# A change to a kernel

A Trainium2 kernel in Tile. Each change is traced through the code before it is run; then its result is given, and at the end why.

## The inputs

From the reference program:

~~~python
D_MODEL = 1024
BATCH = 1
SEQ = 256
DEPTH = 4
N_MIXERS = 3
HEAD_DIM = 64
N_HEADS = 12
MIX_WIDTH = N_HEADS * HEAD_DIM
N_MEM = 256
N_MEM_HEADS = 4
MEM_WIDTH = N_MEM_HEADS * HEAD_DIM
ROPE_DIM = HEAD_DIM // 4
ROPE_THETA = 500000.0
POS_OFFSET_RANGE = 8192
IDX_HEADS = 8
IDX_DIM = 64
TOPK_MAX = 256
QBLOCK_A = 64
DIL_PAIRS = ((128, 1), (512, 4), (2048, 16))
B_GROUP_HEADS = 4
B_V_DIM = MIX_WIDTH // B_GROUP_HEADS
MOBA_BLOCK = 256
MOBA_TOPK = 3
QBLOCK_C = 16
D_FF = -(-8 * D_MODEL // (3 * 256)) * 256
ALPHA = (2 * DEPTH) ** 0.25
BETA = (8 * DEPTH) ** -0.25
LN_EPS = 1e-5
WIDTH_A = 3 * MIX_WIDTH + IDX_HEADS * IDX_DIM + IDX_HEADS + IDX_DIM + MEM_WIDTH
WIDTH_BC = 3 * MIX_WIDTH + MEM_WIDTH
DEPTH_2 = 2
RW_HEADS = 8
RW_HEAD = 64
RW_DIM = RW_HEADS * RW_HEAD
RW_LORA_W = 64
RW_LORA_A = 64
RW_LORA_G = 128
RW_SPLITS = [RW_DIM, 2 * RW_DIM, 3 * RW_DIM, 3 * RW_DIM + RW_LORA_W,
             3 * RW_DIM + RW_LORA_W + RW_LORA_A]
SG_GROUPS = 4
SG_CHUNK = 128
def setup_inputs(seed=0):
    out = dict(first_inputs(seed))
    for name, value in second_inputs(seed + 1).items():
        if name != "x":
            out[name + "_2"] = value
    return out
def setup_inputs(seed=0):
    import zlib
    import numpy as np
    out = dict(_drawn_inputs(seed))
    spreads = {}
    factors = {'mem_ln_g': 8.0,
     'mem_ln_b': 5.239,
     'idx_kn_g': 6.04,
     'idx_kn_b': 8.0,
     'rw_w2_2': 8.0,
     'rw_a0_2': 2.786,
     'rw_k_k_2': 6.945,
     'rw_k_a_2': 4.851,
     'rw_gn_g_2': 8.0,
     'rw_gn_b_2': 8.0,
     'sg_ln_g_2': 8.0,
     'sg_ln_b_2': 8.0,
     'mla_q_norm_2': 8.0,
     'mla_kv_norm_2': 8.0,
     'moe_b_group_2': 8.0,
     'moe_b_expert_2': 8.0}
    for name, (base, spread) in spreads.items():
        noise = np.random.default_rng([zlib.crc32(name.encode()), seed]).standard_normal(out[name].shape)
        drawn = base * np.exp(spread * noise) if base else spread * noise
        out[name] = jnp.asarray(drawn.astype(out[name].dtype))
    for name, factor in factors.items():
        out[name] = (out[name] * factor).astype(out[name].dtype)
    return out
~~~

## The kernel

This version passes the check below. Parts that the changes do not touch are left out, as marked.

~~~python
import itertools
import math
from contextlib import ExitStack, nullcontext
import numpy as np
import concourse.bass as bass
import concourse.tile as tile
from concourse import mybir
from concourse._compat import with_exitstack
from concourse.masks import make_identity
F32 = mybir.dt.float32
F32R = mybir.dt.float32r
I32 = mybir.dt.int32
U8 = mybir.dt.uint8
AF = mybir.ActivationFunctionType
OP = mybir.AluOpType
AX = mybir.AxisListType
PSUM = bass.MemoryType.PSUM
D = 1024
NT = 2
HD = 64
NEG = -1.0e30
SENT = -3.0e38
RSQRT_MAGIC = 1597463007.0
NRAW = 3
NW2 = 4
WCOLS = 512
NWT = 12
SPARE = 2
LO_EVERY = 2
class K:
    def __init__(self, ctx, tc):
        self.tc = tc
        nc = self.nc = tc.nc
        self.const = ctx.enter_context(tc.tile_pool(name="const", bufs=1))
        self.sb = ctx.enter_context(tc.tile_pool(name="sb", bufs=2))
        self.ps = ctx.enter_context(tc.tile_pool(name="ps", bufs=2, space=PSUM))
        self.load = {"act": 0.0, "dve": 0.0}
        self.lo_dve = False
        self.consts()
    def mm(self, shape=(128, 512)):
        return self.ps.tile(list(shape), F32, tag="mm", name="mm", bufs=4)
    def at(self, shape=(128, 512)):
        return self.ps.tile(list(shape), F32, tag="at", name="at", bufs=2)
    def tp(self, shape=(128, 512)):
        return self.ps.tile(list(shape), F32, tag="tp", name="tp", bufs=2)
    def w2(self, shape=(128, 512), dt=F32):
        return self.sb.tile(list(shape), dt, tag="w2", name="w2", bufs=NW2)
    def sm(self, n, dt=F32, tag="sm", bufs=8, pad=16, pool=None):
        return (pool or self.sb).tile([128, n], dt, tag=tag, name=tag, bufs=bufs, padded_shape=[128, pad])
    def consts(self):
        nc, c = self.nc, self.const
        self.ident = c.tile([128, 128], F32, name="ident")
        make_identity(nc, self.ident)
        self.cmask = c.tile([128, 256], F32, name="cmask")
        nc.vector.tensor_scalar(self.cmask, self.distance(), 0.0, NEG, op0=OP.is_lt, op1=OP.mult)
    def distance(self):
        dist = self.w2((128, 256))
        self.nc.gpsimd.iota(dist, pattern=[[-1, 256]], base=128, channel_multiplier=1,
                       allow_small_or_imprecise_dtypes=True)
        return dist
    def bcast_row(self, ap, n, tag, bufs, pool=None):
        t = (pool or self.sb).tile([128, n], F32, tag=tag, name=tag, bufs=bufs)
        self.nc.gpsimd.dma_start(out=t, in_=bass.AP(tensor=ap.tensor, offset=ap.offset, ap=[[0, 128], [1, n]]))
        return t
    def evac(self, out, in_, n=512, on=None):
        if on == "act" or on is None and self.load["act"] + 190 + 0.83 * n <= self.load["dve"] + 70 + 1.04 * n:
            self.load["act"] += 190 + 0.83 * n
            self.nc.scalar.activation(out=out, in_=in_, func=AF.Copy)
        else:
            self.load["dve"] += 70 + 1.04 * n
            self.nc.vector.tensor_copy(out=out, in_=in_)
# ... lines 72 to 91 left out
    def stats(self, x, n):
        nc = self.nc
        k = max(1, n // 512)
        st = self.sb.tile([128, k, 6], F32, tag="bst", name="bst", bufs=4, padded_shape=[128, 2, 6])
        for i in range(k):
            nc.vector.bn_stats(st[:, i, :], x[:, i * (n // k):(i + 1) * (n // k)])
        mv = self.sm(2, tag="mv", bufs=4, pad=4)
        nc.vector.bn_aggr(mv, st)
        return mv
    def xT(self):
        return (self.sb.tile([128, 8, 256], F32R, tag="xh", name="xh", bufs=2),
                self.sb.tile([128, 8, 256], F32R, tag="xl", name="xl", bufs=2))
    def pair(self, pool, tag):
        return [pool.tile([128, 8, 256], F32R, tag=tag + n, name=tag + n, bufs=1) for n in "hl"]
    def transposed(self, x, t, xT):
        hi, lo = xT
        ts = slice(t * 128, t * 128 + 128)
        for b in range(2):
            p = self.tp((128, 4, 128))
            for j in range(4):
                kc = 4 * b + j
                self.nc.tensor.transpose(p[:, j, :], x[:, kc * 128:(kc + 1) * 128], self.ident)
            self.split(hi[:, 4 * b:4 * b + 4, ts], lo[:, 4 * b:4 * b + 4, ts], p)
    def split(self, hi, lo, p):
        n = int(np.prod(p.shape[1:]))
        self.load["act"] += 190 + 0.83 * n
        self.load["dve"] += 70 + 1.04 * n
        self.nc.scalar.activation(out=hi, in_=p, func=AF.Copy)
        self.nc.vector.tensor_tensor(lo, p, hi.bitcast(F32), op=OP.subtract)
    def norm_affine(self, out, y, mv, g, b, eps, n=D):
        nc = self.nc
        rs = self.sm(1, tag="lnrs", bufs=4, pad=4)
        self.rsqrt(rs, mv[:, 1:2], eps)
        for i in range(2):
            s = slice(i * n // 2, (i + 1) * n // 2)
            src = y[i] if isinstance(y, list) else y[:, s]
            nc.vector.scalar_tensor_tensor(out[:, s], src, mv[:, 0:1], g[:, s], op0=OP.subtract, op1=OP.mult)
            last = nc.vector.scalar_tensor_tensor(out[:, s], out[:, s], rs, b[:, s], op0=OP.mult, op1=OP.add)
        return last
    def ln_stats(self):
        return self.sb.tile([128, 2, 6], F32, tag="bst", name="bst", bufs=4, padded_shape=[128, 2, 6])
    def ln_half(self, y, ps, alpha, i, st):
        s = slice(i * 512, i * 512 + 512)
        self.nc.vector.scalar_tensor_tensor(y[:, s], y[:, s], alpha, ps[i], op0=OP.mult, op1=OP.add)
        self.nc.vector.bn_stats(st[:, i, :], y[:, s])
    def ln_end(self, y, st, g, b, eps=1e-5, src=None):
        mv = self.sm(2, tag="mv", bufs=4, pad=4)
        self.nc.vector.bn_aggr(mv, st)
        self.load["dve"] += 5500
        return self.norm_affine(y, src or y, mv, g, b, eps)
    def post(self, xs, ps, alpha, g, b, xT=None):
        last = None
        for t in range(NT):
            with self.tc.issue_after(last.ins) if t else nullcontext():
                st = self.ln_stats()
                for i in range(2):
                    self.ln_half(xs[t], ps[t], alpha, i, st)
                last = self.ln_end(xs[t], st, g, b)
            if xT:
                self.transposed(xs[t], t, xT)
        return xs, xT
    def row_x(self):
        return self.sb.tile([128, D], F32, tag="x", name="x", bufs=2)
    def weight_rings(self, *rings):
        self.wslots = [p for p, n in rings for _ in range(n)]
        self.wcount = dict(rings)
        self.wnext = 0
    def wtiles(self):
        p = self.wslots[self.wnext % len(self.wslots)]
        self.wnext += 1
        return [p.tile([128, WCOLS], F32R, tag=tag, name=tag, bufs=self.wcount[p]) for tag in ("wh", "wl")]
    def lag(self, kcs, n):
        return min(kcs, max(1, (len(self.wslots) - SPARE) * WCOLS // n))
    def lagged(self, kcs, n):
        lag = self.lag(kcs, n)
        for k in range(kcs + lag):
            if k < kcs:
                yield 0, k
            if k >= lag:
                yield 1, k - lag
    def raw(self):
        return self.sb.tile([128, 2048], F32, tag="raw", name="raw", bufs=NRAW)
# ... lines 174 to 201 left out
    def mac(self, p, x, t, kc, w, cols, first, last):
        nc = self.nc
        a, b = cols
        hi, lo = w[a // WCOLS]
        a, b = a % WCOLS, a % WCOLS + b - a
        xh, xl = x[0][:, kc, t * 128:t * 128 + 128], x[1][:, kc, t * 128:t * 128 + 128]
        nc.tensor.matmul(p, xh, hi[:, a:b], start=first, stop=False)
        nc.tensor.matmul(p, xl, hi[:, a:b], start=False, stop=False)
        nc.tensor.matmul(p, xh, lo[:, a:b], start=False, stop=last)
# ... lines 211 to 239 left out
        at = lambda k: (k + first) % kcs
# ... lines 241 to 257 left out
ALPHA = 8.0 ** 0.25
D_FF = 2816
INV_A = [float(np.float32(500000.0) ** np.float32(-np.float32(i) / np.float32(8))) for i in range(8)]
SCALE = 0.125
A0 = (0, 512, 1024, 2048, 1536)
A1 = (0, 512, 1024, 1536)
MEM_T = [(3, 4), (2, 3), (2, 3)]
class First(K):
    def setup(self, A):
# ... lines 267 to 269 left out
        self.cmask2 = self.s1.tile([128, 256], F32, name="cmask2")
        nc.vector.tensor_scalar(self.cmask2, self.cmask, NEG, None, op0=OP.add)
        self.cs = c.tile([128, NT, 2, 8], F32, name="cs")
        inv = c.tile([128, 8], F32, name="inv")
# ... lines 274 to 284 left out
    def dilated_masks(self):
# ... lines 286 to 288 left out
        m1 = self.sk.tile([128, 256], F32, name="dm0")
# ... lines 290 to 293 left out
        for dil in (4, 16):
# ... lines 295 to 298 left out
            m = self.sk.tile([128, 256], F32, name=f"dm{dil}")
# ... lines 300 to 319 left out
    def rope(self, v, t):
        nc = self.nc
        h = v[:, :, 0:16].rearrange("p h (a d) -> p h a d", a=2)
        nh = v.shape[1]
        bc = lambda j: self.cs[:, t, j, None, None, :].to_broadcast([128, nh, 2, 8])
        a = self.s1.tile([128, 8, 2, 8], F32, tag="rope", name="ropea", bufs=4)[:, :nh]
        b = self.s1.tile([128, 8, 2, 8], F32, tag="rope", name="ropeb", bufs=4)[:, :nh]
        nc.vector.tensor_tensor(a, h, bc(0), op=OP.mult)
        nc.vector.tensor_tensor(b, h, bc(1), op=OP.mult)
        nc.vector.tensor_tensor(h[:, :, 0, :], a[:, :, 0, :], b[:, :, 1, :], op=OP.subtract)
        nc.vector.tensor_tensor(h[:, :, 1, :], a[:, :, 1, :], b[:, :, 0, :], op=OP.add)
    def big(self, shape, dt=F32):
        n = int(np.prod(shape[1:]))
        t = self.s1.tile([128, 5632], dt, tag="big", name="big", bufs=2)[:, :n]
        return t.rearrange("p (a b) -> p a b", b=shape[-1]) if len(shape) == 3 else t
    def qk_transposed(self, qkT, p, t, blocks, o0=0):
        for i in range(0, len(blocks), 4):
            bl = blocks[i:i + 4]
            tp = self.tp((128, 4, 128))
            for j, c0 in enumerate(bl):
                self.nc.tensor.transpose(tp[:, j, :], p[:, c0:c0 + 128], self.ident)
            self.evac(qkT[:, o0 + i:o0 + i + len(bl), t * 128:(t + 1) * 128], tp[:, :len(bl), :], len(bl) * 128)
    def softmax_T(self, t, heads, mask, W, scale=SCALE):
        nc = self.nc
        n = len(heads)
# ... lines 345 to 354 left out
        sums = self.sm(n, tag="asums", pad=4)
# ... lines 356 to 358 left out
        rs = self.sm(n, tag="ars", pad=4)
# ... lines 360 to 363 left out
    def prob_T(self, s, n, W):
        nc = self.nc
        nk = W // 128
        tp = self.tp((128, 4, 128))
        for j in range(n):
            for kt in range(nk):
                nc.tensor.transpose(tp[:, j * nk + kt, :], s[:, j, kt * 128:(kt + 1) * 128], self.ident)
        PT = self.pt_tile().rearrange("p (j w) -> p j w", w=128)
        nc.scalar.activation(out=PT[:, :n * nk, :], in_=tp[:, :n * nk, :], func=AF.Copy)
        return PT
    def attn_ring(self, ns=0, tiles=None):
        if tiles is None:
            self.s_tile = self.pt_tile = self.w2
        else:
            self.s_tile = itertools.cycle(tiles[:ns]).__next__
            self.pt_tile = itertools.cycle(tiles[ns:]).__next__
    def attn_plain(self, t, qkT, vt, mask, mixT):
        nc = self.nc
        W = 128 * (t + 1)
        nk = t + 1
        per = 512 // W
        oT = None
        for b0 in range(0, 12, 8):
            oT = self.mm((128, 4, 128))
            hmax = min(12, b0 + 8)
            for h0 in range(b0, hmax, 2 * per):
                for par in range(2):
                    hs = list(range(h0 + par, min(hmax, h0 + 2 * per), 2))
                    r = slice(64 * par, 64 * par + 64)
                    PT = self.softmax_T(t, [(qkT[r, h // 2, t * 128:(t + 1) * 128], qkT[r, 6 + h // 2, 0:W]) for h in hs],
# ... lines 394 to 401 left out
    def attn_dilated(self, t, qkT, vt, mixT):
        nc = self.nc
        W = 128 * (t + 1)
        masks = [m[:, 256 - W:256] if t == 0 else m for m in self.dmask]
        for h in range(4):
# ... lines 407 to 428 left out
            P = s[:, 0, :]
# ... lines 430 to 435 left out
            PT = self.pt_tile().rearrange("p (j w) -> p j w", w=128)
# ... lines 437 to 449 left out
    def attn_mem(self, t, qmT, mkT, mv, mixT):
        nc = self.nc
        oT = self.mm((128, 4, 128))
        for par in range(2):
# ... lines 454 to 457 left out
            P = self.s_tile()[:, :512].rearrange("p (j w) -> p j w", w=256)
            self.softmax_full(P, p, SCALE)
            PT = self.prob_T(P, 2, 256)
# ... lines 461 to 472 left out
        sums = self.sm(2, tag="asums", pad=4)
# ... lines 474 to 476 left out
        rs = self.sm(2, tag="ars", pad=4)
# ... lines 478 to 480 left out
    def mem_setup(self, ms):
        A = self.A
        g = self.bcast_row(A["mem_ln_g"], D, "gb", 2)
        b = self.bcast_row(A["mem_ln_b"], D, "gb", 2)
        self.memT = self.pair(self.s1, "mem")
        for t, m in enumerate(ms):
            mv = self.stats(m, D)
            self.norm_affine(m, m, mv, g, b, 1e-5)
            self.transposed(m, t, self.memT)
    def mem_kv(self, i):
        mkT = self.s1.tile([128, 2, 256], F32, tag="mkT", name="mkT", bufs=1)
        mv = self.s1.tile([128, 2, 256], F32, tag="mv", name="mv", bufs=1)
        def sink(chunk, ps):
            for t in range(2):
                k = self.w2((128, 256))
                self.evac(k, ps[t][:, 0:256], 256)
                self.evac(mv[:, t, :], ps[t][:, 256:512], 256)
                self.qk_transposed(mkT, k, t, [0, 128])
        self.proj(self.memT, self.A["w_mem_kv"][i], [[(0, 512)]], sink)
        return mkT, mv
    def layer(self, i, xs, xT):
        with self.tc.tile_pool(name=f"kind{i}", bufs=1) as self.sk:
            return self.layer_body(i, xs, xT)
    def layer_body(self, i, xs, xT):
        nc = self.nc
        QKV = [[[(a, min(a + 512, 2304))] for a in A0], [[(a, a + 512)] for a in A1], [[(a, a + 512)] for a in A1]]
        if i % 3 == 1:
            self.dilated_masks()
        A = self.A
# ... lines 510 to 521 left out
        mixT = self.xT()
        def heads(dst, ps, t, o0):
            c = self.w2()
            self.evac(c, ps[t])
            self.rope(c.rearrange("p (h d) -> p h d", d=64), t)
            self.qk_transposed(dst, c, t, [0, 128, 256, 384], o0)
# ... lines 528 to 591 left out
        for t in range(NT):
            W = 128 * (t + 1)
# ... lines 594 to 627 left out
        g2 = self.bcast_row(A["ln2_g"][i], D, "gb", 2)
# ... lines 629 to 632 left out
    def topk(self, t, smT, wi, amask):
        nc = self.nc
        W = 128 * (t + 1)
        per = 512 // W
        acc = self.sk.tile([128, 256], F32, tag="idx", name="idx", bufs=3)[:, :W]
        for hs in [range(a + par, a + 2 * per, 2) for a in range(0, 8, 2 * per) for par in range(2)]:
# ... lines 639 to 651 left out
        work = self.sk.tile([128, 256], F32, tag="idx", name="idx", bufs=3)[:, :W]
# ... lines 653 to 659 left out
        am = self.sk.tile([128, 256], F32, tag="am", name="am", bufs=2)[:, :W]
# ... lines 661 to 664 left out
    def run(self, depth=4):
        nc = self.nc
        A = self.A
# ... lines 668 to 678 left out
FIRST = ["x", "mem", "positions", "mem_ln_g", "mem_ln_b", "w_in_a", "idx_kn_g", "idx_kn_b", "w_in_b", "w_in_c",
         "w_mem_kv", "w_out", "ln1_g", "ln1_b", "w_gate_up", "w_down", "ln2_g", "ln2_b"]
DN = 4.0 ** 0.25
INV_M = [float(np.float32(10000.0) ** np.float32(-np.float32(i) / np.float32(16))) for i in range(16)]
GELU_C = math.sqrt(2.0 / math.pi)
DECAY = -0.5 * math.exp(-0.5)
NE = 32
SLOTS = 32
EG = 128 // SLOTS
NG = NE // EG
NMRAW = (4, 4)
NWP = 4
KEEP = 12
SIDE = (0, 2, 0, 0)
def interleave(*gens):
    gens = list(gens)
    while gens:
        gens = [g for g in gens if next(g, gens) is not gens]
class Second(First):
    def setup2(self, A):
# ... lines 699 to 703 left out
        self.slot = c.tile([128, SLOTS], F32, name="slot")
        nc.gpsimd.iota(self.slot, pattern=[[1, SLOTS]], base=0, channel_multiplier=0, allow_small_or_imprecise_dtypes=True)
        self.upper = c.tile([128, 128], F32, name="upper")
        nc.vector.tensor_scalar(self.upper, rel, 0.0, None, op0=OP.is_gt)
        self.dn_ident = c.tile([128, 128], F32, name="dnid")
        nc.vector.tensor_scalar(self.dn_ident, self.ident, DN, None, op0=OP.mult)
        self.ones = c.tile([128, 128], F32, name="ones")
        nc.vector.memset(self.ones, 1.0)
        self.cs2 = c.tile([128, NT, 2, 16], F32, name="cs2")
        inv = c.tile([128, 16], F32, name="inv2")
# ... lines 714 to 722 left out
    def mixer_masks(self, c):
        nc = self.nc
        m = c.tile([128, 2, 128], F32, name="rwmask")
# ... lines 726 to 731 left out
        self.lv0 = c.tile([128, 128], F32, name="lv0")
# ... lines 733 to 736 left out
        for mm in (2, 4, 8, 16, 32):
# ... lines 738 to 743 left out
            k = c.tile([128, 128], F32, name=f"lvm{mm}")
# ... lines 745 to 747 left out
        self.bd = c.tile([128, 128], F32, name="bd")
# ... lines 749 to 751 left out
        self.rst = c.tile([128, 256], F32, name="rst")
        nc.vector.memset(self.rst, 1.0)
        nc.vector.memset(self.rst[:, 0:256:64], 0.0)
    def mem2_setup(self):
        nc = self.nc
        self.mem2T = self.pair(self.xa, "mem")
        for t in range(2):
            m = self.raw()[:, 0:D]
            nc.sync.dma_start(out=m, in_=self.A2["mem"][0, t * 128:(t + 1) * 128, :])
            self.transposed(m, t, self.mem2T)
    def params_T(self):
        nc = self.nc
        A = self.A2
# ... lines 765 to 777 left out
        tp = self.tp((128, 512))
        nc.tensor.transpose(tp[:, :o], rows[:o, :], self.ident[:o, :o])
        cols = self.s2.tile([128, o], F32, name="pcols")
        nc.vector.tensor_copy(out=cols, in_=tp[:, :o])
        half = self.s2.tile([128, 8], F32, name="phalf")
        nc.vector.tensor_scalar(half, cols[:, 14:22], 0.5, None, op0=OP.mult)
        return cols, half
    def mixer_ab(self, xT, side):
        nc = self.nc
        A = self.A2
# ... lines 788 to 790 left out
        wa = self.s2.tile([128, 512], F32, name="wa")
        nc.gpsimd.dma_start(out=wa[0:64, :], in_=A["rw_w2"][0])
        nc.gpsimd.dma_start(out=wa[64:128, :], in_=A["rw_a2"][0])
        g2 = self.s2.tile([128, 512], F32, name="g2")
        nc.gpsimd.dma_start(out=g2, in_=A["rw_g2"][0])
        w = A["ab_w_in"][0]
        lor = self.s2.tile([128, 2, 256], F32, name="lor")
        def mix_sink(dst):
            def f(c0, p):
                c = self.w2((128, 2, 256))
                nc.scalar.activation(out=c, in_=p, func=AF.Copy)
                d = self.w2((128, 2, 256))
                nc.vector.tensor_tensor(d[:, :, 1:256], c[:, :, 0:255], p[:, :, 1:256], op=OP.subtract)
                nc.vector.tensor_scalar(d[:, :, 0:1], p[:, :, 0:1], -1.0, None, op0=OP.mult)
                for i in range(2):
                    j = c0 // 128 + i
                    nc.vector.scalar_tensor_tensor(dst[:, i, :], d[:, i, :], col("ab_mu", j), c[:, i, :],
                                                   op0=OP.mult, op1=OP.add)
            return f
# ... lines 810 to 815 left out
        sg = lor[:, 1, :]
        nc.scalar.activation(out=sg, in_=sg, func=AF.Tanh, scale=0.5)
        nc.vector.tensor_scalar(sg, sg, 1.0, 0.5, op0=OP.add, op1=OP.mult)
        gng = self.bcast_row(A["rw_gn_g"][0], 512, "gb", 2)
        gnb = self.bcast_row(A["rw_gn_b"][0], 512, "gb", 2)
        def project(hf):
            f0 = 256 * hf
            op = {n: self.s3.tile([128, 2, 256], F32, tag="op" + n, name="op" + n, bufs=2 if n == "r" else 1)
                  for n in "krv"}
            self.projT(xT, w, [512 + f0], mix_sink(op["k"]))
            self.projT(xT, w, [f0], mix_sink(op["r"]))
            self.projT(xT, w, [1024 + f0], mix_sink(op["v"]))
            return op
        def prepare(hf, op):
# ... lines 830 to 837 left out
            KK = self.s3.tile([128, 512], F32, tag="opb", name="opb", bufs=1).rearrange("p (i t) -> p i t", i=2)
            EP = self.s3.tile([128, 512], F32, tag="opa", name="opa", bufs=1).rearrange("p (i t) -> p i t", i=2)
            AA = self.w2((128, 2, 256))
# ... lines 841 to 853 left out
            CC = self.w2((128, 2, 256))
# ... lines 855 to 862 left out
            ecc = self.s2.tile([128, 2, 4], F32, tag="ecc", name="ecc", bufs=2)
# ... lines 864 to 866 left out
            for i in range(2):
                for t in range(NT):
                    nc.tensor.matmul(n2[:, i, t, :], sq[:, i, t * 128:(t + 1) * 128], self.bd[:, 0:128:64], start=True, stop=True)
            n2s = self.sm(8, tag="n2", pool=self.s2)
            nc.vector.tensor_copy(out=n2s, in_=n2.rearrange("p a b c -> p (a b c)"))
# ... lines 872 to 874 left out
            rnb = self.w2((128, 8, 64))
            nc.vector.tensor_copy(out=rnb, in_=rn[:, :, None].to_broadcast([128, 8, 64]))
            rnT = self.tp((128, 2, 256))
            for i in range(2):
                for t in range(NT):
                    q = 4 * i + 2 * t
                    nc.tensor.transpose(rnT[:, i, t * 128:(t + 1) * 128],
                                        rnb[:, q:q + 2, :].rearrange("p h d -> p (h d)"), self.ident)
            nc.vector.tensor_tensor(KK, KK, rnT, op=OP.mult)
            yield
            nc.vector.scalar_tensor_tensor(EP, KK, -1.0, EP, op0=OP.mult, op1=OP.mult)
            nc.vector.tensor_tensor(KK, KK, AA, op=OP.mult)
            nc.vector.tensor_tensor(KK, KK, enc, op=OP.mult)
            for i in range(2):
                j = 2 * hf + i
                nc.vector.tensor_scalar(AA[:, i, :], AA[:, i, :], 1.0, col("rw_k_a", j), op0=OP.subtract, op1=OP.mult)
            nc.vector.scalar_tensor_tensor(Kq, AA, 1.0, Kq, op0=OP.add, op1=OP.mult)
            RK = AA
# ... lines 893 to 896 left out
            nc.vector.tensor_tensor(R, R, ec, op=OP.mult)
            yield
            bp = self.at((128, 2, 2, 2))
            for i in range(2):
                for t in range(NT):
                    nc.tensor.matmul(bp[:, i, t, :], RK[:, i, t * 128:(t + 1) * 128], self.bd[:, 0:128:64], start=True, stop=True)
            bon = self.s2.tile([128, 8], F32, tag="bon", name="bon", bufs=2)
            nc.vector.tensor_copy(out=bon, in_=bp.rearrange("p a b c -> p (a b c)"))
            op.update(a=EP, b=KK, ecc=ecc, bon=bon)
        def chains(hf, op):
            return [self.rwkv_pair(2 * hf + i, *[op[n][:, i, :] for n in "abkrv"], op["ecc"][:, i, :],
                                   op["bon"][:, 4 * i:4 * i + 4], gng, gnb, sg, g2, mixT) for i in range(2)]
        def aside(n):
            for _ in itertools.islice(side, n):
                pass
        op0 = project(0)
        self.lo_dve = False
        aside(SIDE[0])
        interleave(prepare(0, op0))
# ... lines 916 to 926 left out
    def rwkv_pair(self, j, AT, BT, KT, RT, V, ecc, bon, gng, gnb, sg, g2, mixT):
        nc = self.nc
        mats = self.s2.tile([128, 4, 4, 128], F32, tag="mats", name="mats", bufs=2)
        for t in range(NT):
            ts = slice(t * 128, t * 128 + 128)
            for h in range(2):
                r = slice(64 * h, 64 * h + 64)
                p = self.at((128, 4, 128))
                for o, L in ((0, BT), (2, KT)):
                    nc.tensor.matmul(p[:, o, :], L[r, ts], AT[r, ts], start=True, stop=True)
                    nc.tensor.matmul(p[:, o + 1, :], L[r, ts], RT[r, ts], start=True, stop=True)
                nc.vector.tensor_tensor(mats[:, 2 * t + h, :, :].rearrange("p (a b) t -> p a b t", b=2),
                                        p.rearrange("p (a b) t -> p a b t", b=2),
                                        self.rwmask[:, None, :, :].to_broadcast([128, 2, 2, 128]), op=OP.mult)
                yield
        tk = self.s2.tile([128, NT, 3, 128], F32, tag="tk", name="tk", bufs=2)
        rh = self.s2.tile([128, NT, 2, 128], F32, tag="rh", name="rh", bufs=2)
        for t in range(NT):
            ts = slice(t * 128, t * 128 + 128)
            tp = self.tp((128, 4, 128))
            for i, src in enumerate((BT, KT, V, AT)):
                nc.tensor.transpose(tp[:, i, :], src[:, ts], self.ident)
            self.evac(tk[:, t, :, :], tp[:, 0:3, :], 384)
            self.evac(rh[:, t, :, 0:64], tp[:, 3, :].rearrange("p (h d) -> p h d", h=2), 128)
            yield
        LT = mats[:, :, 0, :]
        E = self.s2.tile([128, 4, 128], F32, tag="E", name="E", bufs=2)
        nc.vector.tensor_tensor(E, LT, self.lv0[:, None, :].to_broadcast([128, 4, 128]), op=OP.mult)
        nc.vector.tensor_tensor(E, E, self.ident[:, None, :].to_broadcast([128, 4, 128]), op=OP.add)
        Dm = self.s2.tile([128, 4, 128], F32, tag="D", name="D", bufs=2)
        def flip(dst, src):
            tp = self.tp((128, 4, 128))
            for q in range(4):
                nc.tensor.transpose(tp[:, q, :], src[:, q, :], self.ident)
            self.evac(dst, tp)
        flip(Dm, E)
        yield
        av = self.at((128, NT, 2, 128))
        for q in range(4):
            t, h = divmod(q, 2)
            nc.tensor.matmul(av[:, t, h, :], mats[:, q, 2, :], tk[:, t, 2, :], start=True, stop=True)
        for h in range(2):
            self.evac(rh[:, :, h, 64:128], av[:, :, h, 64 * h:64 * h + 64], 128)
        yield
        for m in (2, 4, 8, 16, 32):
            fp = self.at((128, 4, 128))
            for q in range(4):
                nc.tensor.matmul(fp[:, q, :], LT[:, q, :], Dm[:, q, :], start=True, stop=True)
            F = self.s2.tile([128, 512], F32, tag="F", name="F", bufs=2).rearrange("p (q c) -> p q c", q=4)
            nc.vector.tensor_tensor(F, fp, self.lvm[m][:, None, :].to_broadcast([128, 4, 128]), op=OP.mult)
            yield
            gp = self.at((128, 4, 128))
            for q in range(4):
                nc.tensor.matmul(gp[:, q, :], E[:, q, :], F[:, q, :], start=True, stop=True)
            nc.vector.tensor_tensor(Dm, Dm, gp, op=OP.add)
            yield
            flip(E, Dm)
            yield
        hgp = self.at((128, NT, 2, 2, 64))
        for q in range(4):
            nc.tensor.matmul(hgp[:, q // 2, :, q % 2, :], E[:, q, :], rh[:, q // 2, q % 2, :], start=True, stop=True)
        HG = self.s2.tile([128, 512], F32, tag="HG", name="HG", bufs=2).rearrange("p (t x h d) -> p t x h d", t=NT, x=2, h=2)
        self.evac(HG, hgp)
        yield
        qp = self.at((128, 256))
        for q in range(4):
            t, h = divmod(q, 2)
            nc.tensor.matmul(qp[64 * h:64 * h + 64, t * 128:(t + 1) * 128], HG[:, t, 0, h, :], mats[:, q, 1, :], start=True, stop=True)
        QT = self.s2.tile([128, 256], F32, tag="QT", name="QT", bufs=2)
        nc.vector.tensor_tensor(QT, qp, RT, op=OP.add)
        yield
        yp = self.at((128, NT, 128))
        first = True
        for q in range(4):
            t, h = divmod(q, 2)
            hs = slice(64 * h, 64 * h + 64)
            nc.tensor.matmul(yp[:, t, hs], mats[:, q, 1, :], HG[:, t, 1, h, :], start=first, stop=False, skip_group_check=True)
            first = False
            nc.tensor.matmul(yp[:, t, hs], mats[:, q, 3, :], tk[:, t, 2, hs], start=False, stop=False, skip_group_check=True)
        yield
        S = None
        for c in range(4):
            t, ch = divmod(c, 2)
            r = slice(64 * ch, 64 * ch + 64)
            Hc = HG[r, t, 0].rearrange("p h d -> p (h d)")
            Gc = HG[r, t, 1].rearrange("p h d -> p (h d)")
            if c > 0:
                nc.tensor.matmul(yp[r, t, :], QT[:, c * 64:(c + 1) * 64], S, start=False, stop=True, skip_group_check=True)
            if c == 3:
                break
            if c > 0:
                pp = self.tp((128, 128))
                nc.tensor.matmul(pp, Hc, tk[r, t, 0, :], start=True, stop=True)
                Pm = self.s2.tile([128, 128], F32, tag="Pm", name="Pm", bufs=2)
                nc.vector.tensor_tensor(Pm, pp, self.bd, op=OP.mult)
                nc.vector.tensor_tensor(Pm, Pm, self.ident, op=OP.add)
                yield
            zp = self.tp((128, 128))
            nc.tensor.matmul(zp, tk[r, t, 0, :], Gc, start=True, stop=False)
            nc.tensor.matmul(zp, tk[r, t, 1, :], tk[r, t, 2, :], start=False, stop=(c == 0))
            if c > 0:
                nc.tensor.matmul(zp, Pm, S, start=False, stop=True)
            S = self.s2.tile([128, 128], F32, tag="S", name="S", bufs=4)
            nc.vector.scalar_tensor_tensor(S, zp, ecc[:, c:c + 1], self.bd, op0=OP.mult, op1=OP.mult)
            yield
        tag = f"pr{j % 2}"
        mv = self.sm(8, tag=tag, bufs=4, pad=8, pool=self.s2).rearrange("p (q s) -> p q s", s=2)
        for q in range(4):
            t, h = divmod(q, 2)
            st = self.s2.tile([128, 6], F32, tag=tag + "s", name="bst", bufs=4, padded_shape=[128, 12])
            nc.vector.bn_stats(st, yp[:, t, 64 * h:64 * h + 64])
            nc.vector.bn_aggr(mv[:, q, :], st)
        rs = self.sm(4, tag=tag, bufs=4, pad=8, pool=self.s2)
        self.rsqrt(rs, mv[:, :, 1], 64e-5, tag=f"prq{j % 2}", pad=4, pool=self.s2)
        y = self.s2.tile([128, 512], F32, tag="F", name="y", bufs=2)[:, 0:256].rearrange("p (t d) -> p t d", t=NT)
        for q in range(4):
            t, h = divmod(q, 2)
            hs = slice(64 * h, 64 * h + 64)
            nc.vector.tensor_scalar(y[:, t, hs], yp[:, t, hs], mv[:, q, 0:1], rs[:, q:q + 1], op0=OP.subtract, op1=OP.mult)
        yield
        js = slice(128 * j, 128 * j + 128)
        nc.vector.tensor_tensor(y, y, gng[:, None, js].to_broadcast([128, 2, 128]), op=OP.mult)
        nc.vector.tensor_tensor(y, y, gnb[:, None, js].to_broadcast([128, 2, 128]), op=OP.add)
        for q in range(4):
            t, h = divmod(q, 2)
            hs = slice(64 * h, 64 * h + 64)
            nc.vector.scalar_tensor_tensor(y[:, t, hs], tk[:, t, 2, hs], bon[:, q:q + 1], y[:, t, hs], op0=OP.mult, op1=OP.add)
        gp = self.at((128, 2, 128))
        for t in range(NT):
            nc.tensor.matmul(gp[:, t, :], sg[:, t * 128:(t + 1) * 128], g2[:, js], start=True, stop=True)
        nc.vector.tensor_tensor(y, y, gp, op=OP.mult)
        yield
        tp = self.tp((128, 2, 128))
        for t in range(NT):
            nc.tensor.transpose(tp[:, t, :], y[:, t, :], self.ident)
        tpf = tp.rearrange("p t d -> p (t d)")
        self.split(mixT[0][:, j, :], mixT[1][:, j, :], tpf)
    def gelu(self, out, p):
        self.nc.scalar.activation(out=out, in_=p, func=AF.Gelu_apprx_tanh)
    def spatial(self, xT, w, cols, mixT):
        nc = self.nc
        A = self.A2
        lg = self.bcast_row(A["sg_ln_g"][0].rearrange("g d -> (g d)"), 512, "gb", 2)
        lb = self.bcast_row(A["sg_ln_b"][0].rearrange("g d -> (g d)"), 512, "gb", 2)
        ws = self.w2((128, 4, 128))
        nc.gpsimd.dma_start(out=ws, in_=A["sg_ws"][0].rearrange("g t s -> t g s"))
        wp = self.tp((128, 4, 128))
        for g in range(4):
            nc.tensor.transpose(wp[:, g, :], ws[:, g, :], self.ident)
        wT = self.s2.tile([128, 512], F32, tag="HG", name="wT", bufs=2).rearrange("p (g t) -> p g t", g=4)
        causal = self.w2((128, 128))
        nc.vector.tensor_tensor(causal, self.upper, self.ident, op=OP.add)
        nc.vector.tensor_tensor(wT, wp, causal[:, None, :].to_broadcast([128, 4, 128]), op=OP.mult)
        u = [None] * NT
        s0 = self.pc["sg_b"].start
        yt = [None] * NT
        def sink(chunk, ps):
            for t in range(NT):
                if chunk[0][0] == 1792:
                    u[t] = self.s3.tile([128, 512], F32, tag="op" + "ab"[t], name="u", bufs=1)
# ... lines 1087 to 1089 left out
                self.gelu(z, ps[t])
                mv = self.sm(8).rearrange("p (q s) -> p q s", s=2)
                for g in range(4):
                    st = self.sb.tile([128, 6], F32, tag="bst", name="bst", bufs=4, padded_shape=[128, 12])
                    nc.vector.bn_stats(st, z[:, g * 128:(g + 1) * 128])
                    nc.vector.bn_aggr(mv[:, g, :], st)
                rs = self.sm(4)
                self.rsqrt(rs, mv[:, :, 1], 1e-5)
                for g in range(4):
                    gs = slice(g * 128, g * 128 + 128)
                    nc.vector.tensor_scalar(z[:, gs], z[:, gs], mv[:, g, 0:1], rs[:, g:g + 1], op0=OP.subtract, op1=OP.mult)
                nc.vector.tensor_tensor(z, z, lg, op=OP.mult)
                nc.vector.tensor_tensor(z, z, lb, op=OP.add)
                p = self.at((128, 4, 128))
                for g in range(4):
                    nc.tensor.matmul(p[:, g, :], wT[:, g, :], z[:, g * 128:(g + 1) * 128], start=True, stop=True)
# ... lines 1106 to 1111 left out
                for g in range(4):
                    nc.tensor.transpose(tp[:, g, :], yb[:, g * 128:(g + 1) * 128], self.ident)
                ts = slice(t * 128, t * 128 + 128)
                self.split(mixT[0][:, 4:8, ts], mixT[1][:, 4:8, ts], tp)
        self.proj(xT, w, [[(1792, 2304)], [(2304, 2816)]], sink)
    def mla(self, x, xT):
        nc = self.nc
        A = self.A2
        kpe = [None] * NT
        qT = self.s2.tile([128, 16, 256], F32, name="qT")
        kT = self.s2.tile([128, 16, 256], F32, name="kT")
        vv = self.s2.tile([128, NT, 1024], F32, name="vv")
        ring = self.s2.tile([128, 6, 512], F32, name="ring")
        self.attn_ring(3, [ring[:, i, :] for i in range(6)])
        cT = self.xT()
        gq = self.bcast_row(A["mla_q_norm"][0], 256, "gb", 2)
        gk = self.bcast_row(A["mla_kv_norm"][0], 256, "gb", 2)
        def sink(chunk, ps):
            i = chunk[0][0] // 256
            for t in range(NT):
                p = ps[t][:, 0:256]
                if i == 0:
                    k = self.s2.tile([128, 32], F32, tag="kpe", name="kpe", bufs=2)
# ... lines 1135 to 1139 left out
                nc.vector.tensor_scalar(ss, ss, 1.0 / 256, None, op0=OP.mult)
                rs = self.sm(1, tag=f"ss{t}", bufs=4, pad=4, pool=self.s2)
                self.rsqrt(rs, ss, 1e-6)
                nc.vector.scalar_tensor_tensor(c, p, rs, (gq, gk)[i], op0=OP.mult, op1=OP.mult)
                tp = self.tp((128, 2, 128))
                for b in range(2):
                    nc.tensor.transpose(tp[:, b, :], c[:, b * 128:(b + 1) * 128], self.ident)
                ts = slice(t * 128, t * 128 + 128)
                self.split(cT[0][:, 2 * i:2 * i + 2, ts], cT[1][:, 2 * i:2 * i + 2, ts], tp)
# ... lines 1149 to 1152 left out
        def heads_T(dst, src, c, t, on):
            tp = self.tp((128, 4, 128))
            for i in range(4):
                nc.tensor.transpose(tp[0:96, i, :], src[:, i, :], self.ident)
            self.evac(dst[0:96, 4 * c:4 * c + 4, t * 128:(t + 1) * 128], tp[0:96], on=on)
        def sink_q(chunk, ps):
            c = chunk[0][0] // 384
            for t in range(NT):
                q = self.w2((128, 4, 96))
                self.evac(q, ps[t][:, :384].rearrange("p (h d) -> p h d", h=4), 384, on="act")
                self.rope2(q[:, :, 64:96], t, 4)
                heads_T(qT, q, c, t, "act")
        def sink_k(chunk, ps):
            c = chunk[0][0] // 512
            for t in range(NT):
                p = ps[t].rearrange("p (h s d) -> p h s d", h=4, s=2)
                k = self.w2((128, 4, 96))
                self.evac(k[:, :, 0:64], p[:, :, 0, :], 256, on="dve")
                nc.gpsimd.tensor_copy(out=k[:, :, 64:96], in_=kpe[t][:, None, :].to_broadcast([128, 4, 32]))
                self.evac(vv[:, t, c * 256:(c + 1) * 256].rearrange("p (h d) -> p h d", h=4), p[:, :, 1, :], 256, on="act")
                heads_T(kT, k, c, t, ("dve", "act")[t])
# ... lines 1174 to 1180 left out
        for t in range(NT):
            W = 128 * (t + 1)
            nk = t + 1
            per = 512 // W
            for b0 in range(0, 16, 8):
                oT = self.mm((128, 4, 128))
                for h0 in range(b0, b0 + 8, per):
                    hs = list(range(h0, h0 + per))
                    PT = self.softmax_T(t, [(qT[0:96, h, t * 128:(t + 1) * 128], kT[0:96, h, 0:W]) for h in hs],
# ... lines 1190 to 1200 left out
    def rope2(self, v, t, nh):
        nc = self.nc
        h = v.rearrange("p h (a d) -> p h a d", a=2)
        bc = lambda j: self.cs2[:, t, j, None, None, :].to_broadcast([128, nh, 2, 16])
        a = self.s2.tile([128, 4, 2, 16], F32, tag="rope", name="ropea", bufs=4)[:, :nh]
        b = self.s2.tile([128, 4, 2, 16], F32, tag="rope", name="ropeb", bufs=4)[:, :nh]
        nc.vector.tensor_tensor(a, h, bc(0), op=OP.mult)
        nc.vector.tensor_tensor(b, h, bc(1), op=OP.mult)
        nc.vector.tensor_tensor(h[:, :, 0, :], a[:, :, 0, :], b[:, :, 1, :], op=OP.subtract)
        nc.vector.tensor_tensor(h[:, :, 1, :], b[:, :, 0, :], a[:, :, 1, :], op=OP.add)
    def kv_views(self, tiles):
        f = [t.bitcast(F32) for t in tiles]
        return f[0], f[1].rearrange("p a b -> p (a b)").rearrange("p (t n) -> p t n", t=2)
# ... lines 1214 to 1219 left out
        def sink(chunk, ps):
            c = chunk[0][0] - 1024
            for t in range(2):
                self.evac(v[:, t, c:c + 512], ps[t])
# ... lines 1224 to 1226 left out
    def xattn(self, l, xT, kv):
        nc = self.nc
        A = self.A2
        kT, v = kv
        qT = self.s2.tile([128, 8, 256], F32, name="xq")
        def sink(chunk, ps):
            for t in range(NT):
                c = self.w2()
                self.evac(c, ps[t])
                self.qk_transposed(qT, c, t, [0, 128, 256, 384], chunk[0][0] // 128)
# ... lines 1237 to 1242 left out
        for t in range(NT):
            ts = slice(t * 128, t * 128 + 128)
            for h0 in range(0, 4, 2):
# ... lines 1246 to 1250 left out
                P = self.w2((128, 2, 256))
                self.softmax_full(P, p, sc)
                PT = self.prob_T(P, 2, 256)
# ... lines 1254 to 1262 left out
    def moe_route(self, l, xs):
        nc = self.nc
        A = self.A2
# ... lines 1266 to 1269 left out
        br = self.s2.tile([128, 36], F32, tag="br", name="br", bufs=1)
# ... lines 1271 to 1298 left out
        ri = self.s2.tile([128, 16], I32, tag="ri", name="ri", bufs=1)
# ... lines 1300 to 1310 left out
    def moe(self, l, xs, routes, ln):
# ... lines 1312 to 1314 left out
        for t in range(NT):
            for n in range(2):
                with self.tc.issue_after(logits.ins) if t else nullcontext():
                    nc.tensor.matmul(y[t][n], self.dn_ident, xs[t][:, 512 * n:512 * n + 512], start=True, stop=False)
        def combine(n, ogT, ys, last=False):
            for t in range(NT):
                nc.tensor.matmul(y[t][n], ogT[:, t, :], ys, start=False, stop=last)
        self.overflow(l, xs, rk, gm, ri, combine)
        for gi in range(NG):
            es = slice(gi * EG, gi * EG + EG)
            O, Og = [], []
            for t in range(NT):
                O.append(self.s2.tile([128, 128], F32, tag="oh", name="oh", bufs=8))
                Og.append(self.s2.tile([128, 128], F32, tag="oh", name="og", bufs=8))
# ... lines 1329 to 1340 left out
    def overflow(self, l, xs, rk, gm, ri, combine):
        nc, tc = self.nc, self.tc
        any_r = nc.values_load(ri[0:1, 8:9], min_val=0, max_val=8)
        with tc.If(any_r > 0):
            for gi in range(NG):
                n = nc.values_load(ri[0:1, gi:gi + 1], min_val=0, max_val=8)
                es = slice(gi * EG, gi * EG + EG)
                left = self.s2.tile([128, NT, EG], F32, tag="left", name="left", bufs=1)
# ... lines 1349 to 1360 left out
    def sm2(self, n, tag):
        return self.s2.tile([128, n], F32, tag=tag, name=tag, bufs=8, padded_shape=[128, 40])
    def onehots(self, O, Og, rk, gm, n):
        nc = self.nc
        sh = [128, n, SLOTS]
        o = O.rearrange("p (e s) -> p e s", s=SLOTS)
        og = Og.rearrange("p (e s) -> p e s", s=SLOTS)
        nc.vector.tensor_tensor(o, self.slot[:, None, :].to_broadcast(sh), rk[:, :, None].to_broadcast(sh), op=OP.is_equal)
        nc.vector.tensor_tensor(og, o, gm[:, :, None].to_broadcast(sh), op=OP.mult)
    def route(self, lp, br, t):
        nc = self.nc
        PAD = -2.0e30
# ... lines 1373 to 1385 left out
        sg = sm(1)
# ... lines 1387 to 1409 left out
        both, best = sels
# ... lines 1411 to 1421 left out
        s2 = sm2(32)
        nc.vector.tensor_tensor(s2, both, best, op=OP.subtract)
        g = sm2(32)
        nc.vector.tensor_scalar(g, s2, w2, None, op0=OP.mult)
        nc.vector.scalar_tensor_tensor(g, best, w1, g, op0=OP.mult, op1=OP.add)
        return both, g
    def spill(self):
        return self.s2.tile([128, 2048], F32, tag="spill", name="spill", bufs=1)
    def group_tile(self):
        return self.s2.tile([128, 8, 128], F32, tag="xg", name="xg", bufs=1)
    def moe_sources(self, l, gi):
        A = self.A2
        es = slice(gi * EG, gi * EG + EG)
        for n in ("moe_w_gate", "moe_w_up"):
            for kc in range(8):
                yield A[n][l][es, kc * 128:(kc + 1) * 128, :].rearrange("e p n -> p e n")
        for n in range(2):
            for kc in range(4):
                yield A["moe_w_down"][l][es, kc * 128:(kc + 1) * 128, 512 * n:512 * n + 512].rearrange("e p n -> p e n")
    def moe_fill(self, tiles, src):
        n = EG // len(tiles)
        res = []
        for i, t in enumerate(tiles):
            v = t.rearrange("p (e n) -> p e n", n=512)
            self.nc.sync.dma_start(out=v, in_=src[:, i * n:(i + 1) * n, :])
            res += [v[:, e, :] for e in range(n)]
        return res
    def moe_start(self, l):
        self.moe_todo = list(itertools.chain(*[self.moe_sources(l, gi) for gi in range(NG)]))[::-1]
        self.moe_held = []
    def moe_prefetch(self, *spots):
        flat = lambda t: t.rearrange("p a b -> p (a b)").bitcast(F32)
        for s in spots:
            if s == "raw":
                got = [[self.raw()]]
            elif s == "mraw":
                got = [[self.mr.tile([128, 2048], F32, tag="mraw", name="mraw", bufs=self.nmr)]]
# ... lines 1459 to 1471 left out
    def moe_next(self):
        while not self.moe_held:
            self.moe_prefetch(next(self.moe_steady))
        return self.moe_held.pop(0)
    def moe_group(self, l, gi, xs, O, Og, combine, own=False):
# ... lines 1477 to 1487 left out
        tp = self.tp((128, 2, 128))
        for t in range(NT):
            nc.tensor.transpose(tp[:, t, :], Og[t], self.ident)
        ogT = self.s2.tile([128, 2, 128], F32, tag="ogT", name="ogT", bufs=2)
# ... lines 1492 to 1506 left out
        tp = self.tp((128, 4, 128))
# ... lines 1508 to 1522 left out
    def run2(self, xs, xT, upto=99):
        A = self.A2
        tc = self.tc
        rows = lambda n, l: self.bcast_row(A[n][l], D, "gb", 2)
        pool = lambda n: tc.tile_pool(name=n, bufs=1)
# ... lines 1528 to 1574 left out
    def moe_spots(self, lasting, shared, leave):
        while True:
            yield from lasting
            if not leave or len(self.moe_todo) > KEEP:
                yield from shared
            yield from ["raw"] * NRAW
@with_exitstack
def whole_kernel(ctx, tc, first, second, out):
    nc = tc.nc
    k = Second(ctx, tc)
    with tc.tile_pool(name="s1", bufs=1) as k.s1:
        k.setup(first)
        xs, xT = k.run()
    k.setup2(second)
    xs = k.run2(xs, xT)
    for t in range(NT):
        nc.sync.dma_start(out=out[0, t * 128:(t + 1) * 128, :], in_=xs[t])
_SECOND = ["mem", "ab_w_in", "ab_mu", "rw_w0", "rw_w2", "rw_a0", "rw_a2", "rw_g2", "rw_k_k", "rw_k_a", "rw_r_k",
# ... lines 1593 to 1596 left out
def kernel(**inputs):
# ... lines 1598 to 1604 left out
    def arg(name):
        a = _np.ascontiguousarray(inputs[name])
        arrays[f"in_{name}_dram"] = a
        return nc.dram_tensor(f"in_{name}_dram", a.shape, _mybir.dt.from_np(a.dtype), kind="ExternalInput").ap()
    first = {n: arg(n) for n in FIRST}
    second = {n: arg(n + "_2") for n in _SECOND}
    out = nc.dram_tensor("out_0_dram", (1, 256, D), F32, kind="ExternalOutput").ap()
# ... lines 1612 to 1616 left out
~~~

## The check

Each version is built for the chip and then run in the instruction-level simulator with its race detector on. The run must end, and the outputs must be finite and agree with the reference within bounds. A version can fail by a data race, a semaphore race, a deadlock, NaN or inf, wrong values, a read of memory that it has not written, or a refusal by the build. The simulator fills memory that was never written with NaN and refuses most reads of bytes that still belong to an earlier tile. Tile gives a tile its slot at its first write; tiles of one tag take their slots in the order in which the code first writes them, while other ready work may be reordered; a deadlock over slots is found when the kernel is built.

## Change 1, to the kernel above

~~~diff
--- before.py
+++ after.py
@@ -988,6 +988,29 @@
         HG = self.s2.tile([128, 512], F32, tag="HG", name="HG", bufs=2).rearrange("p (t x h d) -> p t x h d", t=NT, x=2, h=2)
         self.evac(HG, hgp)
         yield
+        js = slice(128 * j, 128 * j + 128)
+        gp = self.at((128, 2, 128))
+        for t in range(NT):
+            nc.tensor.matmul(gp[:, t, :], sg[:, t * 128:(t + 1) * 128], g2[:, js], start=True, stop=True)
+        gb = self.s2.tile([128, 4, 128], F32, tag="D", name="gates", bufs=2)
+        nc.vector.tensor_tensor(gb[:, 0:2, :], gp, gng[:, None, js].to_broadcast([128, 2, 128]), op=OP.mult)
+        for q in range(4):
+            t, h = divmod(q, 2)
+            hs = slice(64 * h, 64 * h + 64)
+            nc.vector.scalar_tensor_tensor(gb[:, 2 + t, hs], tk[:, t, 2, hs], bon[:, q:q + 1], gnb[:, 128 * j + 64 * h:128 * j + 64 * h + 64],
+                                           op0=OP.mult, op1=OP.add)
+        nc.vector.tensor_tensor(gb[:, 2:4, :], gb[:, 2:4, :], gp, op=OP.mult)
+        yield
+        heads = lambda t, x, r: HG[r, t, x].rearrange("p h d -> p (h d)")
+        pp = self.tp((128, 2, 128))
+        for c in (1, 2):
+            t, ch = divmod(c, 2)
+            r = slice(64 * ch, 64 * ch + 64)
+            nc.tensor.matmul(pp[:, c - 1, :], heads(t, 0, r), tk[r, t, 0, :], start=True, stop=True)
+        Pm = self.s2.tile([128, 512], F32, tag="F", name="Pm", bufs=2)[:, 0:256].rearrange("p (c d) -> p c d", c=2)
+        nc.vector.tensor_tensor(Pm, pp, self.bd[:, None, :].to_broadcast([128, 2, 128]), op=OP.mult)
+        nc.vector.tensor_tensor(Pm, Pm, self.ident[:, None, :].to_broadcast([128, 2, 128]), op=OP.add)
+        yield
         qp = self.at((128, 256))
         for q in range(4):
             t, h = divmod(q, 2)
@@ -1008,24 +1031,15 @@
         for c in range(4):
             t, ch = divmod(c, 2)
             r = slice(64 * ch, 64 * ch + 64)
-            Hc = HG[r, t, 0].rearrange("p h d -> p (h d)")
-            Gc = HG[r, t, 1].rearrange("p h d -> p (h d)")
             if c > 0:
                 nc.tensor.matmul(yp[r, t, :], QT[:, c * 64:(c + 1) * 64], S, start=False, stop=True, skip_group_check=True)
             if c == 3:
                 break
-            if c > 0:
-                pp = self.tp((128, 128))
-                nc.tensor.matmul(pp, Hc, tk[r, t, 0, :], start=True, stop=True)
-                Pm = self.s2.tile([128, 128], F32, tag="Pm", name="Pm", bufs=2)
-                nc.vector.tensor_tensor(Pm, pp, self.bd, op=OP.mult)
-                nc.vector.tensor_tensor(Pm, Pm, self.ident, op=OP.add)
-                yield
             zp = self.tp((128, 128))
-            nc.tensor.matmul(zp, tk[r, t, 0, :], Gc, start=True, stop=False)
+            nc.tensor.matmul(zp, tk[r, t, 0, :], heads(t, 1, r), start=True, stop=False)
             nc.tensor.matmul(zp, tk[r, t, 1, :], tk[r, t, 2, :], start=False, stop=(c == 0))
             if c > 0:
-                nc.tensor.matmul(zp, Pm, S, start=False, stop=True)
+                nc.tensor.matmul(zp, Pm[:, c - 1, :], S, start=False, stop=True)
             S = self.s2.tile([128, 128], F32, tag="S", name="S", bufs=4)
             nc.vector.scalar_tensor_tensor(S, zp, ecc[:, c:c + 1], self.bd, op0=OP.mult, op1=OP.mult)
             yield
@@ -1042,19 +1056,8 @@
         for q in range(4):
             t, h = divmod(q, 2)
             hs = slice(64 * h, 64 * h + 64)
-            nc.vector.tensor_scalar(y[:, t, hs], yp[:, t, hs], mv[:, q, 0:1], rs[:, q:q + 1], op0=OP.subtract, op1=OP.mult)
-        yield
-        js = slice(128 * j, 128 * j + 128)
-        nc.vector.tensor_tensor(y, y, gng[:, None, js].to_broadcast([128, 2, 128]), op=OP.mult)
-        nc.vector.tensor_tensor(y, y, gnb[:, None, js].to_broadcast([128, 2, 128]), op=OP.add)
-        for q in range(4):
-            t, h = divmod(q, 2)
-            hs = slice(64 * h, 64 * h + 64)
-            nc.vector.scalar_tensor_tensor(y[:, t, hs], tk[:, t, 2, hs], bon[:, q:q + 1], y[:, t, hs], op0=OP.mult, op1=OP.add)
-        gp = self.at((128, 2, 128))
-        for t in range(NT):
-            nc.tensor.matmul(gp[:, t, :], sg[:, t * 128:(t + 1) * 128], g2[:, js], start=True, stop=True)
-        nc.vector.tensor_tensor(y, y, gp, op=OP.mult)
+            nc.vector.scalar_tensor_tensor(y[:, t, hs], yp[:, t, hs], mv[:, q, 0:1], gb[:, t, hs], op0=OP.subtract, op1=OP.mult)
+            nc.vector.scalar_tensor_tensor(y[:, t, hs], y[:, t, hs], rs[:, q:q + 1], gb[:, 2 + t, hs], op0=OP.mult, op1=OP.add)
         yield
         tp = self.tp((128, 2, 128))
         for t in range(NT):
~~~

### Trace

1. The hunks, all in `rwkv_pair`.
- Hunk 1a: hoists the gate matmul `gp` (tag "at", PSUM, 2 slots). Adds SBUF tile `gb` [128,4,128] under tag "D" (bufs=2, shared with `Dm`), written from `gp`, `gng`, `tk`, `bon`, `gnb`.
- Hunk 1b: one PSUM tile `pp` [128,2,128] (tag "tp") takes two matmuls, c=1 and c=2. `Pm` becomes a [128,2,128] view under tag "F" (bufs=2, shared with `F` and `y`). Two new yields.
- Hunk 2: removes the per-chunk `pp`/`Pm` and one yield. `zp` reads `Pm[:, c - 1, :]`.
- Hunk 3: the epilogue becomes two `scalar_tensor_tensor` per q, reading `gb`; one yield goes.

2. Arithmetic. Old: y = (((yp − mean)·rs)·gng + gnb + v·bon)·gp. New: `gb[:, 0:2]` = gp·gng, and `gb[:, 2 + t, hs]` = (v·bon + gnb)·gp. The epilogue gives (yp − mean)·gp·gng·rs + (v·bon + gnb)·gp, the same expression up to fp32 rounding. The column slice `gnb[:, 128*j + 64*h : +64]` matches the old `js` then `hs`: j=3, h=1 gives 448:512, inside 512. All four q write both halves of `gb[:, 2]` and `gb[:, 3]` before the final multiply by `gp` reads them.

3. Operand legality. Each new VectorE instruction has at most one PSUM tensor input (`gp`, `pp` or `yp`); `mv`, `rs` and `bon` are SBUF pointer scalars. The two-SBUF-input instructions (`tk` with `gnb`, `y` with `gb`, `Pm` with `ident`) all start at partition 0, so the quadrants agree.

4. Are the moved reads written in time? `sg`, `g2`, `gng` and `gnb` are written in `mixer_ab` before `project(0)`. `bon` is written at the end of `prepare`, before `op.update(... bon=bon)`, which `chains` needs. `tk` is filled for t=0,1 at the top of `rwkv_pair`, and `HG` by `self.evac(HG, hgp)` just above. Each is written earlier in the trace under its own name.

5. Tag "D" with two chains A (i=0) and B (i=1). The driver of `chains` is in lines left out; `interleave` steps its generators in turn. The writes are Dm_A, Dm_B, gb_A, gb_B. gb_A needs a slot freed by a `Dm`. The last read of Dm_A is `flip(E, Dm)` at m=32, traced before `hgp`, and it depends on nothing later. gb_B takes Dm_B's slot in the same way. The next half's `Dm` waits for the `gb` reads in the epilogue, which need nothing from that half under the printed lines. No cycle forms here.

6. Tag "F". The writes are F_A, F_B for m=2..32, then Pm_A, Pm_B, y_A, y_B. The last `F` is read by the m=32 `gp` matmuls, before `Pm`. Pm_A is last read at c=2 by `matmul(zp, Pm[:, 1, :], S)`, and y_A is first written after the c loop. So y_A waits only on work traced earlier. The padded size [128,512] is unchanged.

7. Tags "at" and "tp". For "at": hgp_A, hgp_B, gp_A, gp_B, qp_A, qp_B, yp_A, yp_B. Each `gp` is released by the last `gb` multiply in its own segment. `yp` is now the final "at" tile of the chain. For "tp": `pp` is read once, by the first `Pm` multiply, then `zp` follows. No slot is held across a wait on a later tile. SBUF use shrinks, because tag "Pm" is gone.

8. The written-bits in `pp`. Both matmuls carry `start=True, stop=True`. The second clears the bank's bits but not the data, and nothing accumulates afterwards into `pp[:, 0, :]`, so both results survive the clearing.

9. The `pp` loop by hand.
- c=1: `divmod(1, 2)` gives t=0, ch=1, r=64:128. The stationary operand is `HG[64:128, 0, 0]` and the moving one is `tk[64:128, 0, 0, :]`, so K=64 from partition 64. The output is `pp[:, 0, :]`, partitions 0–127, bytes 0–511 of the bank.
- c=2: t=1, ch=0, r=0:64. The operands start at partition 0 with K=64. The output is `pp[:, 1, :]`, partitions 0–127, bytes 512–1023 of the same bank.

The Trainium skill, page "TensorE: Matmul & The Clock Gate", states that the row position of a tile follows from the partition where the operands start, and that small-K matmuls in distinct row groups run concurrently. These two matmuls are therefore row tiles (64,0) and (0,0) of one 64-row tiling.

10. Do the two writes share a bank at the same time? `pp` is one tile of 1 KiB per partition, padded to one bank, and both matmuls write all four quadrants. The Trainium skill, page "PSUM — Partial Sum Buffer", states that different row tiles may not access one bank at once, that software must synchronise them, and that two such TensorE writes into one bank and quadrant raise the collision error at four or more fp32 columns. Here there are 128 columns. In-order start and completion of matmuls does not prevent overlap.

11. Is anything ordering them? The two matmuls are adjacent in the trace, on the same engine. They write disjoint bytes. The second reads only `HG` and `tk`, which are already complete for the first. Tile gives two TensorE instructions on one bank of one tile queue order only, and that does not suffice across row tiles of one tiling mode that write the same quadrant. No full-array matmul or wait is traced between them; one from the other chain lands there only by scheduling chance. The old code gave each c its own `self.tp((128, 128))` tile, with the recurrence on `S` between them. The conflict is new and stands.

12. The remaining TensorE neighbours. The `gp` matmuls have K=128 (`sg[:, t*128:(t+1)*128]` spans all partitions), so they use the full array. In `zp`, the first two matmuls share the row range r, and the third, `Pm[:, c - 1, :]` against `S`, is K=128 and accumulates on the same bytes as before. Index check: c=1 reads `Pm[:, 0]`, built from t=0, r=64:128; c=2 reads `Pm[:, 1]`, built from t=1, r=0:64. Both match the removed `Hc` and `tk[r, t, 0, :]`.

13. Removed blocks. The waits that went with them were the slot waits on tag "Pm", the per-chunk `pp` slot waits, and the late "at" slot wait of `gp`. Only the separation of the two `pp` writes mattered, and step 11 shows it lost.

14. Weighing. The algebra, indices, first writes and slot orders close in steps 2 to 8 and 12. One fault remains: two unsynchronised TensorE writes from row tiles 64 and 0 into the single bank of `pp`, present in every call of `rwkv_pair` and first met at j=0. The forecast is a PSUM bank conflict reported as a data race.

Verdict before the run: it fails with a data race (chance of passing: 12 in 100).

### Result

The version failed with a data race.

~~~text
PsumBankConflict: PSUM bank conflict (core 0): PE WRITE(tp_14255) and the earlier PE WRITE(tp_14255) both use PSUM bank 0, partitions 0-31, and nothing orders them: the earlier instruction is PE instruction #6848 and engine PE is only synchronized with PE instructions through #6839. PSUM collision: two Tensor Engine matmuls from different row tiles (stationary operands at SBUF partitions 64 and 0, tiling mode 64x128) write the same PSUM bank quadrant (partitions 0-127 and 0-127) without ordering. The PE array runs different row tiles of one tiling mode concurrently; on trn2 this is NRT error 1004 (PSUM_COLLISION) at 4 or more fp32 columns per matmul and silently wrong sums at 1-2 columns.
Prior Instruction I-14256 :  PE Matmult out=[dt.float32@tp_14255_set:[[256, 128], [1, 128]]] in=[dt.float32@tk_13658_set+49152:[[768, 64], [1, 128]], dt.float32@HG_14226_set+32768:[[512, 64], [1, 128]]] start_tensor_calc=True stop_tensor_calc=True tile_size=(64, 128) tile_position=(64, 0) 
Current Instruction I-14257 :  PE Matmult out=[dt.float32@tp_14255_set+128:[[256, 128], [1, 128]]] in=[dt.float32@tk_13658_set+384:[[768, 64], [1, 128]], dt.float32@HG_14226_set+256:[[512, 64], [1, 128]]] start_tensor_calc=True stop_tensor_calc=True tile_size=(64, 128) tile_position=(0, 0) 
~~~

## Trying a fix

Steps 9 to 11 found this. `tp_14255` is `pp`: prior I-14256, PE #6848, is c=1 at partition 64; current I-14257 is c=2 at partition 0, synchronized only through #6839. Each row tile needs its own PSUM tile.

~~~diff
--- before.py
+++ after.py
@@ -1003,11 +1003,11 @@
         yield
         heads = lambda t, x, r: HG[r, t, x].rearrange("p h d -> p (h d)")
-        pp = self.tp((128, 2, 128))
+        Pm = self.s2.tile([128, 512], F32, tag="F", name="Pm", bufs=2)[:, 0:256].rearrange("p (c d) -> p c d", c=2)
         for c in (1, 2):
             t, ch = divmod(c, 2)
             r = slice(64 * ch, 64 * ch + 64)
-            nc.tensor.matmul(pp[:, c - 1, :], heads(t, 0, r), tk[r, t, 0, :], start=True, stop=True)
-        Pm = self.s2.tile([128, 512], F32, tag="F", name="Pm", bufs=2)[:, 0:256].rearrange("p (c d) -> p c d", c=2)
-        nc.vector.tensor_tensor(Pm, pp, self.bd[:, None, :].to_broadcast([128, 2, 128]), op=OP.mult)
+            pp = self.tp((128, 128))
+            nc.tensor.matmul(pp, heads(t, 0, r), tk[r, t, 0, :], start=True, stop=True)
+            nc.vector.tensor_tensor(Pm[:, c - 1, :], pp, self.bd, op=OP.mult)
         nc.vector.tensor_tensor(Pm, Pm, self.ident[:, None, :].to_broadcast([128, 2, 128]), op=OP.add)
         yield
~~~

The two live `pp` tiles cannot share a bank, and a reused "tp" slot waits for the multiply that reads it. Each multiply follows its matmul and depends on no later tile, so two slots suffice. `Pm` keeps its size and both halves are written before `ident` is added. The remaining risk is a slot cycle through tags "D" or "F" in the left-out driver; the printed lines show none. Chance of passing: 88 in 100.

The patched version passed the check.

The run confirms that the conflict is gone and that no second fault lay behind it in the simulator; the patched version was not run on a chip. The patch cures the fault and adds no order between the two matmuls beyond slot reuse. It gives up the shared `pp` and its single mask multiply. "Each row tile needs its own PSUM tile" is too strict: a real wait between the writes would also do.

## Why change 1 failed

The rule that decides is in the message and in the Trainium skill, page "PSUM — Partial Sum Buffer": different row tiles may not access one bank at once, and software must synchronise them. Both put the threshold for error 1004 at 4 fp32 columns; each matmul here writes 128, so a chip would be harmed too (not run on a chip). Before the change, a separate `self.tp((128, 128))` per chunk protected these lines.

The trace in hindsight. Steps 9 to 11 decided it and hold. For the detector, the message settles the doubt in step 11 about a matmul from the other chain landing between the two: whatever was scheduled there, the detector finds nothing that orders the second write behind the first. Step 5 assumed that the left-out driver interleaves the two chains, and steps 6 and 7 inherited that order. One sentence of step 7 is too broad: "No slot is held across a wait on a later tile." `yp` holds its "at" slot while its last matmuls wait, through `S`, for the later `zp` tiles. That makes no cycle, because no `zp` waits for an "at" slot. The patched version keeps `gb` under tag "D", `Pm` under tag "F" and the new epilogue, which agrees with steps 2 to 6 and 12 in the simulator. It no longer has the shared `pp` of step 8, so its pass does not test that step.

To carry over. When a change packs several matmul outputs into one PSUM tile, compute the start partition of each matmul's operands. If K is below 128, the starts differ (here 64 and 0) and the tiling mode is the same, check that the row tiles do not write the same PSUM bank quadrant, which separate live tiles ensure, or that a real wait or an explicit drain lies between the writes.
